# A change to a kernel

A Trainium2 kernel in raw Bass. Each change is traced through the code before it is run; then its result is given, and at the end why.

## The inputs

From the reference program:

~~~python
D_MODEL = 2048
BATCH = 1
SEQ = 256
DEPTH = 2
N_HEADS = 32
HEAD_DIM = 64
SWA_KV_HEADS = 4
SWA_WINDOW = 128
Q_BLOCK = 128
NSA_KV_HEADS = 4
CMP_LEN = 32
CMP_STRIDE = 16
CMP_HIDDEN = 512
SEL_LEN = 64
SEL_TOPK = 16
NSA_WINDOW = 512
D_FF = 5632
CONV_WIDTH = 3
RMS_EPS = 1e-6
MASK_VALUE = -1e30
FORCE_VALUE = 1e30
N_MIXERS = 2
N_SWA_LAYERS = (DEPTH + 1) // 2
N_NSA_LAYERS = DEPTH // 2
SWA_IN = N_HEADS * HEAD_DIM + 2 * SWA_KV_HEADS * HEAD_DIM
NSA_IN = N_HEADS * HEAD_DIM + 6 * NSA_KV_HEADS * HEAD_DIM + 3 * N_HEADS
F32 = jnp.float32
kernel_name = 'hybrid_swa_sink_nsa_convffn'
_drawn_inputs = setup_inputs
def setup_inputs(seed: int = 0) -> dict:
    key = jax.random.key(seed)
    ks = iter(jax.random.split(key, 32))
    def rnd(shape, scale):
        return jax.random.normal(next(ks), shape, jnp.float32) * scale
    HD = N_HEADS * HEAD_DIM
    return {
        'x': rnd((BATCH, SEQ, D_MODEL), 1.0),
        'norm_g': 1.0 + rnd((DEPTH, 4, D_MODEL), 0.02),
        'swa_w_in': rnd((N_SWA_LAYERS, D_MODEL, SWA_IN), D_MODEL ** -0.5),
        'swa_b_in': rnd((N_SWA_LAYERS, SWA_IN), 0.02),
        'swa_sinks': rnd((N_SWA_LAYERS, N_HEADS), 0.5),
        'swa_w_o': rnd((N_SWA_LAYERS, HD, D_MODEL), HD ** -0.5),
        'swa_b_o': rnd((N_SWA_LAYERS, D_MODEL), 0.02),
        'nsa_w_in': rnd((N_NSA_LAYERS, D_MODEL, NSA_IN), D_MODEL ** -0.5),
        'nsa_cmp_pe': rnd((N_NSA_LAYERS, 2, CMP_LEN, HEAD_DIM), 0.1),
        'nsa_cmp_w1': rnd((N_NSA_LAYERS, 2, CMP_LEN * HEAD_DIM, CMP_HIDDEN), (CMP_LEN * HEAD_DIM) ** -0.5),
        'nsa_cmp_b1': rnd((N_NSA_LAYERS, 2, CMP_HIDDEN), 0.02),
        'nsa_cmp_w2': rnd((N_NSA_LAYERS, 2, CMP_HIDDEN, HEAD_DIM), CMP_HIDDEN ** -0.5),
        'nsa_cmp_b2': rnd((N_NSA_LAYERS, 2, HEAD_DIM), 0.02),
        'nsa_w_o': rnd((N_NSA_LAYERS, HD, D_MODEL), HD ** -0.5),
        'ffn_w_gate': rnd((DEPTH, D_MODEL, D_FF), D_MODEL ** -0.5),
        'ffn_w_up': rnd((DEPTH, D_MODEL, D_FF), D_MODEL ** -0.5),
        'ffn_conv_w': rnd((DEPTH, CONV_WIDTH, D_FF), CONV_WIDTH ** -0.5),
        'ffn_conv_b': rnd((DEPTH, D_FF), 0.02),
        'ffn_w_down': rnd((DEPTH, D_FF, D_MODEL), D_FF ** -0.5),
    }
def setup_inputs(seed=0):
    import zlib
    import numpy as np
    out = dict(_drawn_inputs(seed))
    spreads = {}
    factors = {'nsa_cmp_b1': 6.862, 'nsa_cmp_b2': 4.131, 'ffn_conv_b': 3.557}
    for name, (base, spread) in spreads.items():
        noise = np.random.default_rng([zlib.crc32(name.encode()), seed]).standard_normal(out[name].shape)
        drawn = base * np.exp(spread * noise) if base else spread * noise
        out[name] = jnp.asarray(drawn.astype(out[name].dtype))
    for name, factor in factors.items():
        out[name] = (out[name] * factor).astype(out[name].dtype)
    return out
~~~

## The kernel

This version passes the check below. Parts that the changes do not touch are left out, as marked.

~~~python
from contextlib import ExitStack
import numpy as np
import concourse.bass as bass
from concourse import mybir
F32 = mybir.dt.float32
F32R = mybir.dt.float32r
ALU = mybir.AluOpType
ACT = mybir.ActivationFunctionType
P = 128
S = 256
D = 2048
F = 5632
# ... lines 13 to 16 left out
KT = D // P
FT = F // P
UNIT = 512
UT = UNIT // P
NF = F // UNIT
CK = 2
CW = CK * UNIT
RING = 4
CH = KT // CK
CHF = FT // CK
FC = CK * P
# ... lines 28 to 34 left out
TT = S // P
NP = 16
KV0, Q0, O0, FF0, DN0 = 0, 1, 5, 9, 31
KC1, KS1, KW1, WK1, WV1, Q1, O1, FF1, DN1 = 35, 36, 37, 38, 39, 40, 44, 48, 70
# ... lines 39 to 43 left out
TURNED_SUMS = 2
X_BANKS = 3
BLOCKS = 16
LAG = 2
FIRST_SLOT = 3
# ... lines 49 to 58 stand in the diff
CHUNKS = first_chunk(UNITS)
MIXED_AT = first_chunk(KS1)
def used_up(u, c=CH - 1):
    return MIXED_AT + MIXED.index((u, c)) + 1
# ... lines 63 to 66 left out
def halves_before(u):
    without = [b for base in (O0, DN0, O1, DN1) for b in range(base, base + 4)]
# ... lines 69 to 127 left out
def build_program(nc, x, gains, stream, b_in, b_o, sinks, conv, pe, b1, w2, b2k, b2v, w_gates, out):
    with ExitStack() as ctx:
        def sb(name, shape, dt=F32, c=ctx):
            return c.enter_context(nc.sbuf_tensor(name, [P] + shape if isinstance(shape, list) else shape, dt))
        def sem(name):
            return ctx.enter_context(nc.semaphore(name))
        sets = [ctx.enter_context(nc.psum_tensor(f"set{i}", [P, UT, 512], F32)) for i in range(2)]
# ... lines 135 to 137 left out
        norm_banks = [sets[0], sets[1], sets[0], sets[1], sets[1]]
# ... lines 139 to 174 left out
        with ExitStack() as c:
            bo_rows = sb("bo_rows", [D], F32, c)
            gain_rows = sb("gain_rows", [D], F32, c)
# ... lines 178 to 187 left out
        with ExitStack() as c:
            out_f = sb("out_f", [KT, S], F32, c)
        with ExitStack() as c:
# ... lines 191 to 228 left out
            with ExitStack() as c2:
                wg_raw = sb("wg_raw", [KT, 96], F32, c2)
# ... lines 231 to 254 left out
        half_ready, evacuated = sem("half_ready"), sem("evacuated")
        const_in, late_in, filled = sem("const_in"), sem("late_in"), sem("filled")
        gains_in, rows_in, bo_in = sem("gains_in"), sem("rows_in"), sem("bo_in")
        x_in = [sem(f"x_in{c}") for c in range(CH)]
        post_in = sem("post_in")
        rows_turned = sem("rows_turned")
        q_scaled = sem("q_scaled")
# ... lines 262 to 267 stand in the diff
        r_spread, rnorm_ready = sem("r_spread"), sem("rnorm_ready")
        y_first, y_scaled = sem("y_first"), sem("y_scaled")
        y_part_sum, y_part_ready, y_root, y_inverse = sem("y_part_sum"), sem("y_part_ready"), sem("y_root"), sem("y_inverse")
        k_dup_ready, v_turned, v_ready = sem("k_dup_ready"), sem("v_turned"), sem("v_ready")
# ... lines 272 to 293 left out
        out_ready, out_done = sem("out_ready"), sem("out_done")
        diag_part = sem("diag_part")
# ... lines 296 to 300 left out
        def turn_bank(c, kt, t):
            return 2 if c == 0 and kt == 1 else t if c == 0 else c % 2
        def turned_half(n):
            return [norm_banks[n][:, t, t * P:(t + 1) * P] for t in range(TT)]
        def h_before(n):
            return CH * n
# ... lines 307 to 339 left out
        def before_in_set(u):
            for v in range(u - 1, -1, -1):
                if set_of(v) == set_of(u):
                    return v
            return None
        block = ctx.enter_context(nc.Block())
        @block.sync
        def _(sp):
# ... lines 348 to 353 left out
            def x_chunk(c):
                sp.dma_start(xT[:, c * CK:(c + 1) * CK], x[:, c * CK:(c + 1) * CK]).then_inc(x_in[c], 16)
            x_chunk(0)
            for j in range(CK):
                sp.dma_start(raw[:, 0, j * UNIT:(j + 1) * UNIT],
                             stream[0][:, j * UNIT:(j + 1) * UNIT]).then_inc((raw_first, raw_in[0])[j], 16)
            for s in range(1, RING):
                x_chunk(s)
                sp.dma_start(raw[:, s, :], stream[s]).then_inc(raw_in[s], 16)
            for s in range(RING):
                x_chunk(RING + s)
            sp.dma_start(post_sb[:, 0:4], gains.rearrange("p (n two) k -> p n two k", two=2)[:, :, 1]).then_inc(post_in, 16)
            sp.dma_start(post_sb[:, 4], b_o).then_inc(post_in, 16)
            for s in range(RING):
                sp.wait_ge(lo_ready, s + 1)
                sp.dma_start(raw[:, s, :], stream[RING + s]).then_inc(raw_in[s], 16)
            for dst, src in consts:
                sp.dma_start(dst, src).then_inc(const_in, 16)
            turns = stream.rearrange("(n s) p c -> n s p c", s=RING)
            def fetch_run(lo, hi):
                with sp.Fori(0, (hi - lo) // RING) as n:
                    for s in range(RING):
                        sp.wait_ge(lo_ready, n * RING + (lo - RING + s + 1))
                        sp.dma_start(raw[:, s, :], turns[n + lo // RING, s]).then_inc(raw_in[s], 16)
            def fetch_outputs(o):
                for n, (k, c) in enumerate(PAIR_ORDER):
                    g = first_chunk(o) + n
                    sp.wait_ge(lo_ready, g - RING + 1)
                    sp.dma_start(raw[:, g % RING, :], stream[first_chunk(o + k) + c]).then_inc(raw_in[g % RING], 16)
# ... lines 383 to 385 left out
            for n, (u, c) in enumerate(MIXED):
                g = MIXED_AT + n
                sp.wait_ge(lo_ready, g - RING + 1)
                sp.dma_start(raw[:, g % RING, :], stream[first_chunk(u) + c]).then_inc(raw_in[g % RING], 16)
            fetch_run(MIXED_AT + len(MIXED), first_chunk(O1))
            fetch_outputs(O1)
            fetch_run(first_chunk(O1 + 2), CHUNKS)
# ... lines 393 to 399 stand in the diff
            nc.gpsimd.memset(eps[:], EPS).then_inc(filled, 1)
            nc.gpsimd.memset(ident[:], 0.0).then_inc(filled, 1)
            pool.wait_ge(filled, 3)
            nc.gpsimd.affine_select(out=ident[:], in_=ident[:], compare_op=ALU.not_equal, fill=1.0, base=0,
# ... lines 404 to 422 left out
            def bias_tables(layer):
# ... lines 424 to 427 left out
                for i in range(HPG):
                    slope = float(np.exp2(np.float32(-8.0 * (i + 1) / NH)))
                    step(nc.gpsimd.tensor_scalar(bias[:, i, :], dist[:], slope, 1.0, ALU.mult, ALU.mult))
# ... lines 431 to 464 left out
            for layer in range(2):
                if layer == 1:
                    pool.wait_ge(chunk_used, first_chunk(KC1))
# ... lines 468 to 476 left out
                def normalize(m):
# ... lines 478 to 483 left out
                    pool.sem_inc(passed_pool, 1)
                    ends = (0, P, CAUSAL)
                    for h, s in enumerate(pair_heads(layer, m)):
                        i, kind = attention_items(layer)[s]
                        if kind == "swa":
# ... lines 489 to 492 left out
                            nc.gpsimd.tensor_scalar(e[:, P:S], e[:, P:S], recip[:, n, h, 1:2], 1.0, ALU.mult,
                                                    ALU.mult).then_inc(probs_ready, 1)
# ... lines 495 to 507 left out
                def next_bias(m):
# ... lines 509 to 511 left out
                    for h, s in enumerate(pair_heads(layer, m)):
# ... lines 513 to 516 left out
                        pool.sem_inc(passed_pool, 1)
                        t = bias_c[:].rearrange("p a b n -> p (a b n)") if kind == "cmp" else bias[:, i, :]
                        nc.gpsimd.tensor_scalar(t, t, 0.25, 1.0, ALU.mult, ALU.mult).then_inc(bias_ready, 1)
# ... lines 520 to 536 left out
        def _(pe):
            mm = nc.tensor.matmul
            def chunk(c, last_c, g, slot, u, rhs, width, kt0, at, tile_before=None, spread=0, low_ready=0):
                w = width
                for j in range(CK):
# ... lines 542 to 549 left out
                    if first and low_ready:
                        pe.wait_ge(lo_ready, g + 1)
                        for t in range(UT):
                            if t >= CK and set_of(u) == 0:
                                pe.wait_ge(evacuated, UT * (u - 1) + CK * (t - 1))
                            elif at is not None:
                                pe.wait_ge(evacuated, at + t)
# ... lines 557 to 559 left out
                        for t in range(UT):
                            mm(sets[set_of(u)][:, t, w:2 * w], whi[:, slot, t * P:(t + 1) * P], r[:, w:2 * w], start=False,
                               stop=False)
                        continue
                    if u == KV0 and j == 0 and c < last_c:
# ... lines 565 to 572 left out
                        if c == 0:
                            pe.wait_ge(h_ready, 1)
                            pe.wait_ge(lo_ready, 1)
                        continue
                    for t in range(UT + 1):
                        if t < UT:
                            if tile_before and t % CK == 0:
                                tile_before(c * UT + j * CK + t // CK)
                            if c == 0 and j == 0 and at is not None:
                                pe.wait_ge(evacuated, at + t)
# ... lines 583 to 592 left out
                            if t < UT:
                                high(t)
                            if t > 0:
                                last = low(t - 1)
                last.then_inc(chunk_used, 1)
            def unit(u, source, lp=None, width=S, waits=None, tile_before=None, after_chunk=None, spread=0, low_ready=0):
                n = CH
                v = before_in_set(u)
                more_g, more_e = (lp[0] * lp[1], lp[0] * lp[2]) if lp else (0, 0)
                at = None if v is None else more_e + (UT * v + 1)
                for c in range(n):
                    g0 = first_chunk(u) + c
                    if waits:
                        waits(c)
                    chunk(c, n - 1, more_g + g0, g0 % RING, u, lambda kt: source[:, kt, :], width, CK * c, at,
# ... lines 608 to 610 left out
            def token_chunk(u, k, source, c, g, tile_before=None):
# ... lines 612 to 616 left out
                for m, (j, t, i) in enumerate(turns):
                    kt = CK * c + j
                    cols = slice(j * UNIT, (j + 1) * UNIT)
                    if tile_before and m % 3 == 0:
                        tile_before(m // 3)
                    if kt == 0 and i == 0:
                        pe.wait_ge(evacuated, UT * (u if u == O1 else u - 1))
                    if m == 0:
                        pe.wait_ge(lo_ready, g + 1)
                    part = slice(S * (i == 2) + t * P, S * (i == 2) + (t + 1) * P)
                    w = wlo if i == 1 else whi
                    final = kt == CK * n - 1 and i == 2
                    ins = mm(sets[0][:, CK * (k % 2) + t, :], source[:, kt, part], w[:, g % RING, cols],
# ... lines 630 to 644 left out
                                (lambda tile, n=n: before(n * UT + tile)) if n * UT <= LAST_SLOT else None)
            def turn_x(n, c):
                if n == 0:
                    pe.wait_ge(x_in[c], 16)
# ... lines 649 to 655 stand in the diff
                if n == 4 and c >= UT:
                    pe.wait_ge(out_ready, c - UT + 1)
                for kt in range(CK):
                    for t in range(TT):
                        if c == 0 and 1 <= n < 4:
                            if kt == 0 and t == 1:
                                ins.then_inc(x_half_turned, 1)
                                keep_busy(1)
                                pe.wait_ge(x_half, TT * n)
                            if kt == 1 and t == 0:
                                ins.then_inc(x_half_turned, 1)
                                pe.wait_ge(x_ready, CH * (n - 1) + 1)
                        if n == 0:
                            o = norm_banks[n][:, c % X_BANKS, t * S + kt * P:t * S + (kt + 1) * P]
                            src = xT[:, c * CK + kt, t * P:(t + 1) * P]
                        else:
                            o = norm_banks[n][:, c % UT if n == 4 else turn_bank(c, kt, t), kt * S + t * P:kt * S + (t + 1) * P]
                            src = x_sb[:, c, t, kt * P:(kt + 1) * P]
                        ins = nc.tensor.transpose(o, src, ident[:])
                ins.then_inc(x_turned, 1)
            def h_waits(n):
                def waits(c):
                    if n > 0 and c == 0:
                        pe.wait_ge(h_hi_half, n)
# ... lines 680 to 684 left out
                    elif c + 1 < CH:
                        turn_x(n, c + 1)
                    pe.wait_ge(h_ready, h_before(n) + c + 1)
                return waits
# ... lines 689 to 696 stand in the diff
                    mm(sets[1][:, UT - 1, 0:P], ones[:], ident[:], start=True, stop=True)
            def warm_up():
                for _ in range(FIRST_PRODUCTS):
                    mm(sets[1][:, UT - 1, 0:P], ones[:], ones[:], start=True, stop=True)
            def spread_r(n):
                if n == 0:
                    pe.wait_ge(post_in, 32)
                    nc.tensor.transpose(norm_banks[0][0:5 * KT, UT - 1, S:S + P], post_sb[:].rearrange("p a b -> p (a b)"),
                                        ident[:])
                pe.wait_ge(diag_ready, n + 1)
                mm(norm_banks[n][:, UT - 1, 0:S], ones[:], diag[:].rearrange("p a b -> p (a b)"), start=True,
                   stop=True).then_inc(r_spread, 1)
            def q_chunk(u, c, g, banks, tile_before=None):
                slot = g % RING
                for j in range(CK):
                    kt = CK * c + j
                    r = hs[:, kt, :]
                    if kt == KT - 1 or kt == 0 and u > Q1:
# ... lines 715 to 717 left out
                    for n, (t, i) in enumerate(turns):
                        if tile_before and n % 6 == 0:
                            tile_before(c * UT + j * CK + n // 6)
                        if kt == 0 and n == 0:
                            if u in (Q0 + 1, KW1):
                                pe.wait_ge(rnorm_ready, 1 if u < KW1 else 3)
                            if u in (Q0 + 2, Q0 + 3):
                                pe.wait_ge(evacuated, UT * (u - 1))
                            if u in (Q1, Q1 + 1):
                                pe.wait_ge(evacuated, UT * ((KW1 if u == Q1 else KS1) + 1))
                        if kt == 0 and n in (0, 6) and u in (Q1 + 2, Q1 + 3):
                            pe.wait_ge(evacuated, UT * (u - 1) + (2 if n == 0 else 4))
                        if j == 0 and n == 0:
                            pe.wait_ge(lo_ready, g + 1)
                        cols = slice(j * UNIT + t * P, j * UNIT + (t + 1) * P)
                        w = (wlo if i == 2 else whi)[:, slot, cols]
                        ins = mm(sets[0][:, banks[t // 2], (t % 2) * S:(t % 2 + 1) * S], w, r[:, S:2 * S] if i == 1 else r[:, 0:S],
# ... lines 735 to 745 left out
            def attention(layer, host):
# ... lines 747 to 752 left out
                def scores(m, n):
# ... lines 754 to 761 left out
                    if kind == "cmp":
                        for p in range(HPG // 2):
                            pe.wait_ge(evacuated, UT * (q0 + g) + p + 1)
# ... lines 765 to 768 left out
                    if kind == "swa":
                        pe.wait_ge(evacuated, UT * (q0 + g) + i // 2 + 1)
# ... lines 771 to 869 left out
            def compress_chunk(u, c, g):
                n = u - WK1
                if c == 0:
                    pe.wait_ge(block_ready, n + 1)
                    pe.wait_ge(pads_ready, n + 1)
                    pe.wait_ge(evacuated, UT * (KC1 + 1))
# ... lines 876 to 890 left out
            def gate_products(c):
                o = sets[1][0:96, 1, :]
                if c == 0:
                    pe.wait_ge(wg_ready, 1)
                    pe.wait_ge(evacuated, UT * (KC1 + 1))
# ... lines 896 to 955 left out
            for layer in range(2):
# ... lines 957 to 964 left out
                else:
                    turn_x(n, 0)
                    unit(KC1, hs, waits=h_waits(n), tile_before=mid_chunk(n), low_ready=n)
# ... lines 968 to 998 left out
            def tail_tiles(c):
                for kt in range(CK):
                    for t in range(TT):
                        yield (t, slice(kt * P, (kt + 1) * P), sets[1][:, c, kt * S + t * P:kt * S + (t + 1) * P])
# ... lines 1003 to 1016 stand in the diff
        def _(act):
            A = nc.scalar.activation
            def split(g0, more=0, turn=0):
# ... lines 1020 to 1023 left out
                A(whi[:, slot, :], raw[:, slot, :], ACT.Copy).then_inc(hi_ready, 1)
            def loop_terms(lp):
                return (lp[0] * lp[1], lp[0] * (lp[1] // RING * 16), lp[0] * lp[2]) if lp else (0, 0, 0)
            def unit_first_half(u, lp=None, bias_of=None, scale=1.0, width=S, by_tile=False):
# ... lines 1028 to 1030 left out
                if bias_of is None:
                    if scale == 1.0 and not by_tile:
                        A(half[:, st, :, 0:width], sets[st][:, :, 0:width], ACT.Copy).then_inc(half_ready, UT)
                    else:
                        for t in range(UT):
                            A(half[:, st, t, :], sets[st][:, t, 0:S], ACT.Copy, scale=scale).then_inc(half_ready, 1)
                else:
                    for t in range(UT):
                        A(half[:, st, t, :], sets[st][:, t, 0:S], ACT.Identity, bias=bias_of(t),
                          scale=scale).then_inc(half_ready, 1)
            def unit(u, evac, lp=None, done=RING, after_split=None, norm_next=False):
                more, turn, _ = loop_terms(lp)
                n = CHF if (DN0 <= u < DN0 + 4 or u >= DN1) else CH
# ... lines 1044 to 1052 left out
            def load_sqrt():
                A(spare[:], eps[:], ACT.Sqrt)
            def take_root(k):
                act.wait_ge(total_sq, k + 1)
                A(root[:], sq_total[:], ACT.Sqrt, bias=eps[:], scale=1.0 / D).then_inc(root_ready, 1)
            def square_x(n, q):
                if n > 0:
                    act.wait_ge(x_ready, CH * (n - 1) + CK * (q + 1))
                else:
                    act.wait_ge(x_copied, CK * (q + 1))
                for t in range(TT):
                    if q > 0:
                        act.wait_ge(x_squared, 8 * n + 2 * (q - 1) + t + 1)
                    elif n > 0:
# ... lines 1067 to 1072 stand in the diff
                for kt in range(CK):
                    if c == 0 and kt == 0:
# ... lines 1075 to 1080 stand in the diff
                    ins = A(hs[:, c * CK + kt, 0:S], norm_banks[n][:, turn_bank(c, kt, 0), kt * S:(kt + 1) * S], ACT.Copy,
                            scale=g_sb[:, gain, c * CK + kt:c * CK + kt + 1])
                ins.then_inc(h_hi_ready, 1)
            def high_of_x(c):
                act.wait_ge(x_in[c], 16)
                for kt in range(CK):
                    k = c * CK + kt
                    ins = A(hs[:, k, 0:S], xT[:, k, :], ACT.Copy, scale=g_sb[:, 0, k:k + 1])
# ... lines 1089 to 1091 left out
            def bias_kv(which):
                act.wait_ge(summed, which + 1)
                t = (k_raw, v_raw)[which]
                for f in range(2):
                    b = 16 + 2 * which + f
                    A(t[:, 0, f, :], t[:, 0, f, :], ACT.Identity, bias=b_in_sb[:, b:b + 1]).then_inc(kv_biased, 1)
            def split_first():
                for j in range(CK):
                    act.wait_ge((raw_first, raw_in[0])[j], 16)
                    A(whi[:, 0, j * UNIT:(j + 1) * UNIT], raw[:, 0, j * UNIT:(j + 1) * UNIT],
                      ACT.Copy).then_inc((hi_first, hi_ready)[j], 1)
# ... lines 1103 to 1137 left out
            def y_evac(u, n, k):
                biased = O0 <= u < O0 + 4
                def evac():
                    for t in range(TT):
                        act.wait_ge(y_first if t == 0 else chunk_used, 4 * n + k + 1 if t == 0 else end_of(u))
                        src = sets[0][:, CK * (k % 2) + t, :]
                        if biased:
                            act.wait_ge(evacuated, UT * u + CK * (t + 1))
# ... lines 1146 to 1151 left out
                        A(dst, src, ACT.Square, accum_out=sq_y[:, t, k:k + 1]).then_inc(y_squared, 1)
# ... lines 1153 to 1158 left out
            def attention(layer, host):
# ... lines 1160 to 1163 left out
                def copy_turned(m, h):
                    act.wait_ge(probs_turned, item(layer, m, h) + 1)
                    if pair_item(layer, m)[1] == "cmp":
# ... lines 1167 to 1169 left out
                        A(turned_c[:, 0, :], ps_turned[:, 0:S], ACT.Copy).then_inc(turned_copied, 1)
# ... lines 1171 to 1177 left out
                    A(turned[:, n, h, 0:wide], ps_turned[:, 0:wide], ACT.Copy).then_inc(turned_copied, 1)
                def copy_scores(m):
                    g = group_pair(layer, m)[0]
                    act.wait_ge(cmp_scored, g + 1)
                    A(scored_c[:], ps_scores[0][1][:, 0:S], ACT.Copy).then_inc(cmp_copied, 1)
                def exponents(m, h):
                    g, n = group_pair(layer, m)
                    i, kind = attention_items(layer)[attention_pairs(layer)[n][h]]
                    if kind == "cmp":
                        act.wait_ge(cmp_step, g * 6 + 3)
                        A(probs_c[:], probs_c[:], ACT.Exp, scale=-1.0).then_inc(exp_ready, 1)
# ... lines 1189 to 1200 left out
                def pair_high(m):
# ... lines 1202 to 1204 left out
                    A(os_[:, g * 4 + p, 0:S], ps_o[:, 0:S], ACT.Copy).then_inc(o_hi_ready, 1)
                def twin_high(m):
                    act.wait_ge(o_ready, items_through(layer, m + 1))
                    A(os_[:, m:m + 2, 0:S], ps_o[:].rearrange("p (a s) -> p a s", a=2), ACT.Copy).then_inc(o_hi_ready, 2)
# ... lines 1209 to 1251 left out
            for layer in range(2):
# ... lines 1253 to 1264 left out
                def block_high(n):
                    act.wait_ge(block_built, n + 1)
                    A(blocks[n][:, :, 0, 0:GROUPS * NC], block_f[:], ACT.Copy).then_inc(block_hi, 1)
                def gate_weights_high():
                    act.wait_ge(late_in, 64)
                    A(wg_split[:, :, 0, :], wg_raw[:], ACT.Copy).then_inc(wg_hi, 1)
                def copy_z(n):
# ... lines 1272 to 1276 left out
                    A(z_sb[:], sets[1][:, 3 * n, :], ACT.Copy).then_inc(z_ready, 1)
                def copy_gates():
                    act.wait_ge(gate_dot, 1)
                    A(gate_t[0:96, :], sets[1][0:96, 1, 0:S], ACT.Copy).then_inc(gate_half, 1)
# ... lines 1281 to 1288 left out
                def copy_values():
                    for w in range(2):
                        act.wait_ge(v_turned, 2 + w)
                        A(v_nat[:, w].rearrange("p a b -> p (a b)"), sets[1][:, 1 - w, :], ACT.Copy).then_inc(v_ready, 1)
                def after_values():
                    if layer == 0:
                        act.wait_ge(v_turned, 1)
                        A(v_nat[:, 0].rearrange("p a b -> p (a b)"), sets[1][:, 0, :], ACT.Copy).then_inc(v_ready, 1)
# ... lines 1297 to 1309 left out
                    A(vc_all[0:GROUPS * NC, :], ps_o[0:GROUPS * NC, 0:HD], ACT.Copy).then_inc(vc_ready, 1)
                def q_bias(u):
                    if layer == 1:
                        return
                    for t in range(UT):
                        act.wait_ge(prepared, 2)
                        act.wait_ge(q_scaled, UT * (u - Q0) + t + 1)
                        A(qg[:, t, :], qg[:, t, :], ACT.Identity,
                          bias=b_q[:, UT * (u - Q0) + t:UT * (u - Q0) + t + 1]).then_inc(evacuated, 1)
                def copy_repeated():
                    act.wait_ge(vc_rep_done, 1)
                    A(vc_rep[:, 0, :], sets[1][:, 0, 0:GROUPS * HD], ACT.Copy).then_inc(vc_rep_hi, 1)
# ... lines 1322 to 1350 left out
                else:
                    unit(q0, lambda: q_bias(q0), after_split=after_split)
                    act.wait_ge(rows_turned, 1)
                    act.dma_start(rows.rearrange("n (k f) -> (n k) f", f=P), post_rows[0:5 * KT, :]).then_inc(rows_made, 16)
# ... lines 1355 to 1359 left out
                act.dma_start(gain_rows[:], rows[n].partition_broadcast(P)).then_inc(rows_in, 16)
# ... lines 1361 to 1367 left out
                def ffn_pair(ff, lp, f, first=False):
# ... lines 1369 to 1374 left out
                    A(gate[:], gate[:], ACT.Silu).then_inc(gate_ready, 1)
# ... lines 1376 to 1380 left out
                    A(hid[:, bass.ds(f * UT, UT), 0:S], gate[:], ACT.Copy).then_inc(hid_hi, 1)
# ... lines 1382 to 1384 left out
                act.wait_ge(chunk_used, first_chunk(dn))
                act.dma_start(gain_rows[:], rows[n + 1].partition_broadcast(P)).then_inc(rows_in, 16)
                load_sqrt()
                for k in range(4):
# ... lines 1389 to 1398 stand in the diff
            def split(g0, more=0):
                slot = g0 % RING
                dve.wait_ge(hi_ready, more + (g0 + 1))
                V.tensor_tensor(wlo[:, slot, :], raw[:, slot, :], whi[:, slot, :].bitcast(F32),
# ... lines 1403 to 1405 left out
            def unit(u, evac, lp=None, done=RING, after_split=None, norm_next=False):
                more, _ = loop_terms(lp)
                n = CHF if (DN0 <= u < DN0 + 4 or u >= DN1) else CH
# ... lines 1409 to 1417 left out
            def add_halves(u, dst, lp=None, scale=None, width=S):
                _, more_e = loop_terms(lp)
                st = set_of(u)
                for t in range(UT):
                    dve.wait_ge(half_ready, more_e + (halves_before(u) + t + 1))
                    b, h = sets[st][:, t, width:2 * width], half[:, st, t, 0:width]
                    if scale is None:
                        ins = V.tensor_tensor(dst(t), h, b, ALU.add)
                    else:
                        ins = V.scalar_tensor_tensor(dst(t), b, scale, h, ALU.mult, ALU.add)
                    ins.then_inc(evacuated, 1)
# ... lines 1429 to 1438 left out
            def part_of_y(n):
                V.tensor_reduce(y_part[:], sq_y[:, :, 0:3], mybir.AxisListType.X, ALU.add).then_inc(y_part_sum, 1)
                dve.wait_ge(y_part_sum, n + 1)
                V.tensor_scalar(y_part[:], y_part[:], 1.0 / D, EPS, ALU.mult, ALU.add).then_inc(y_part_ready, 1)
# ... lines 1443 to 1446 left out
            def low_of_h(n, gain, c):
                dve.wait_ge(*((h_hi_half, n) if c == 0 else (h_hi_ready, h_before(n) + c + 1)))
                for kt in range(CK):
                    if c == 0 and kt == 1:
                        ins.then_inc(h_half, 1)
                        dve.wait_ge(h_hi_ready, h_before(n) + 1)
                    k = c * CK + kt
                    if k == 0:
                        for t, src in enumerate(turned_half(n)):
                            at_t = slice(t * P, (t + 1) * P)
                            ins = V.scalar_tensor_tensor(hs[:, 0, S:2 * S][:, at_t], src, g_sb[:, gain, 0:1],
                                                         hs[:, 0, at_t].bitcast(F32), ALU.mult, ALU.subtract)
                        continue
                    ins = V.scalar_tensor_tensor(hs[:, k, S:2 * S], norm_banks[n][:, turn_bank(c, kt, 0), kt * S:(kt + 1) * S],
                                                 g_sb[:, gain, k:k + 1], hs[:, k, 0:S].bitcast(F32),
                                                 ALU.mult, ALU.subtract)
                ins.then_inc(h_ready, 1)
# ... lines 1464 to 1467 left out
            def low_of_x(c):
# ... lines 1469 to 1475 left out
                ins.then_inc(h_ready, 1)
            def copy_x(c):
                dve.wait_ge(x_turned, c + 1)
                V.tensor_copy(x_sb[:, c].rearrange("p t f -> p (t f)"), norm_banks[0][:, c % X_BANKS, :]).then_inc(x_copied, 1)
# ... lines 1480 to 1504 left out
            def after_q0_split(c):
# ... lines 1506 to 1511 left out
                if c == RING + 3:
                    dve.wait_ge(const_in, 16 * N_CONST)
                    V.tensor_scalar(b_q[:], b_in_sb[:, 0:16], -HD ** -0.5, None, ALU.mult).then_inc(prepared, 1)
                    V.tensor_scalar(neg_sinks[:], sinks_sb[:], -1.0, None, ALU.mult).then_inc(prepared, 1)
# ... lines 1516 to 1523 left out
            def scale_y(u, n, k, t):
                cols = slice(k * UNIT, (k + 1) * UNIT)
                gain = gain_rows[:, cols].rearrange("p (a f) -> p a f", a=CK)
                part = y[:, CK * k:CK * (k + 1), t, :]
                dve.wait_ge(y_squared, 8 * n + 2 * k + t + 1)
                if O0 <= u < O0 + 4:
                    V.tensor_tensor(part, part, gain, ALU.mult).then_inc(y_scaled, 1)
                    return
                V.tensor_tensor(part, sets[0][:, CK * (k % 2) + t, :].rearrange("p (a f) -> p a f", a=CK), gain,
                                ALU.mult).then_inc(evacuated, CK)
            def y_evac(u, n, k):
                def evac():
# ... lines 1536 to 1539 left out
                    if O0 <= u < O0 + 4:
                        bias_row = bo_rows[:, k * UNIT:(k + 1) * UNIT].rearrange("p (a f) -> p a f", a=CK)
                        for t in range(TT):
                            dve.wait_ge(y_first if t == 0 else chunk_used, 4 * n + k + 1 if t == 0 else end_of(u))
                            V.tensor_tensor(y[:, CK * k:CK * (k + 1), t, :],
                                            sets[0][:, CK * (k % 2) + t, :].rearrange("p (a f) -> p a f", a=CK), bias_row,
                                            ALU.add).then_inc(evacuated, CK)
# ... lines 1547 to 1551 left out
            def add_y(lo, hi, done, by, f=slice(0, FC)):
                for t in range(TT):
                    ins = V.scalar_tensor_tensor(x_sb[:, lo:hi, t, f], y[:, lo:hi, t, f], r_token[:, t:t + 1],
                                                 x_sb[:, lo:hi, t, f], ALU.mult, ALU.add)
                ins.then_inc(done, by)
            def norms(n, u_last, gain, u=None):
                if n == 0:
                    dve.wait_ge(y_scaled, 7)
# ... lines 1560 to 1565 stand in the diff
                    else:
                        dve.wait_ge(evacuated, UT * (u_last + 1))
                if u is None:
                    for t in range(TT):
                        inverse_of_y(n, t)
                        V.tensor_scalar(diag[:, t, :], ident[:], r_token[:, t:t + 1], None, ALU.mult).then_inc(diag_part, 1)
                        ins = V.scalar_tensor_tensor(x_sb[:, 2, t, :], y[:, 2, t, :], r_token[:, t:t + 1], x_sb[:, 2, t, :],
                                                     ALU.mult, ALU.add)
                    ins.then_inc(x_ready, 1)
                    for c in range(3, CH):
# ... lines 1576 to 1581 stand in the diff
                    inverse_of_y(n, t)
# ... lines 1583 to 1598 stand in the diff
                split(g0 + 6)
                low_of_h(n + 1, gain, 5)
                split(g0 + 7)
                token_sum(sq_x, x_squared, 8 * (n + 2))
                low_of_h(n + 1, gain, 6)
                token_inverse(n + 1)
                make_diag()
                low_of_h(n + 1, gain, 7)
            def spread_to_rnorm(n):
                dve.wait_ge(r_spread, n + 1)
                if n == 0:
                    V.tensor_copy(post_rows[0:5 * KT, :], norm_banks[0][0:5 * KT, UT - 1, S:S + P]).then_inc(rows_turned, 1)
                V.tensor_copy(rnorm[:], norm_banks[n][:, UT - 1, 0:S]).then_inc(rnorm_ready, 1)
                dve.wait_ge(rnorm_ready, n + 1)
            def times_r(u, t, k):
                dve.wait_ge(evacuated, UT * (u + 1))
                V.tensor_tensor(t, t, row_of_r(t.shape[1]), ALU.mult).then_inc(summed, 1)
                dve.wait_ge(summed, k)
            def attention(layer, host):
# ... lines 1618 to 1621 left out
                def add_bias(m, h):
# ... lines 1623 to 1641 left out
                    dve.sem_inc(passed_dve, 1)
# ... lines 1643 to 1650 left out
                def reciprocals(m):
# ... lines 1652 to 1654 left out
                    if kind == "cmp":
# ... lines 1656 to 1662 left out
                        V.tensor_tensor(sum_c[:], sum_c[:], gates_c, ALU.mult).then_inc(cmp_step, 1)
                        dve.wait_ge(cmp_step, g * 6 + 6)
                        V.tensor_tensor(probs_c[:], probs_c[:], sum_c[:].unsqueeze(3).to_broadcast([P, TT, HPG, NP]),
                                        ALU.mult).then_inc(cmp_probs, 1)
# ... lines 1667 to 1761 left out
            for layer in range(2):
# ... lines 1763 to 1780 left out
                def read_kv(n):
                    dve.wait_ge(chunk_used, used_up((KS1, KW1)[n]))
                    for k, t in enumerate((k_raw, v_raw)):
                        V.tensor_tensor(t[:, n], sets[0][:, 2 * n + k, :].rearrange("p (f s) -> p f s", f=2), row_of_r(2),
                                        ALU.mult).then_inc(evacuated, 2)
                    dve.wait_ge(evacuated, UT * ((KS1, KW1)[n] + 1))
                    dve.sem_inc(summed, 1)
                def sum_gates():
                    dve.wait_ge(gate_half, 1)
                    V.tensor_tensor(gate_t[0:96, :], gate_t[0:96, :], sets[1][0:96, 1, S:2 * S], ALU.add).then_inc(gate_summed, 1)
# ... lines 1791 to 1948 left out
~~~

## The check

Each version is built for the chip and then run in the instruction-level simulator with its race detector on. The run must end, and the outputs must be finite and agree with the reference within bounds. A version can fail by a data race, a semaphore race, a deadlock, NaN or inf, wrong values, a read of memory that it has not written, or a refusal by the build. The simulator fills memory that was never written with NaN and refuses most reads of bytes that still belong to an earlier tile.

## Change 1, to the kernel above

~~~diff
--- before.py
+++ after.py
@@ -49,10 +49,10 @@
 COMPRESSED, COMPRESSED_TURNED = -1, -2
 LAST_SLOT = 47
 PAIR_ORDER = [(0, c) for c in range(5)] + [(1, 0), (0, 5)] + [(1, c) for c in range(1, 6)] + [(0, 6), (0, 7), (1, 6), (1, 7)]
-IDLE_PRODUCTS = (4, 3)
+IDLE_PRODUCTS = (4, 3, 9)
 BLOCK_SPLITS = (8, 10, 12, 14)
 FIRST_PRODUCTS = 10
-OUT_PARTS = [(0, 4, 2), (4, 8, 4), (8, 12, 6), (12, 14, 7), (14, 15, 8), (15, 16, 9)]
+OUT_PARTS = [(0, 4, 2), (4, 8, 4), (8, 12, 6), (12, 14, 7), (14, 15, 8)]
 def first_chunk(u):
     longer = min(max(u - DN0, 0), 4) + min(max(u - DN1, 0), 4)
     return CH * u + (CHF - CH) * longer
@@ -262,6 +262,7 @@
         rows_made, x_copied, kv_biased = sem("rows_made"), sem("x_copied"), sem("kv_biased")
         prepared = sem("prepared")
         x_half, x_half_turned, h_hi_half, h_half = sem("x_half"), sem("x_half_turned"), sem("h_hi_half"), sem("h_half")
+        last_copied, last_y_copied, last_scaled = sem("last_copied"), sem("last_y_copied"), sem("last_scaled")
         x_ready, x_turned, h_hi_ready, h_ready = sem("x_ready"), sem("x_turned"), sem("h_hi_ready"), sem("h_ready")
         x_squared, y_squared, total_sq = sem("x_squared"), sem("y_squared"), sem("total_sq")
         root_ready, r_ready, diag_ready = sem("root_ready"), sem("r_ready"), sem("diag_ready")
@@ -393,7 +394,9 @@
             for lo, hi, copies in OUT_PARTS:
                 sp.wait_ge(out_ready, copies)
                 sp.dma_start(out[:, lo:hi], out_f[:, lo:hi]).then_inc(out_done, 16)
-            sp.wait_ge(out_done, 16 * len(OUT_PARTS))
+            sp.wait_ge(last_copied, 1)
+            sp.dma_start(out[:, KT - 1:KT], out_f[:, KT - 1:KT]).then_inc(out_done, 16)
+            sp.wait_ge(out_done, 16 * (len(OUT_PARTS) + 1))
         @block.gpsimd
         def _(pool):
             nc.gpsimd.memset(ones[:], 1.0).then_inc(filled, 1)
@@ -649,7 +652,7 @@
                     if c >= X_BANKS:
                         pe.wait_ge(x_copied, c - X_BANKS + 1)
                 elif n < 4 and c == 0:
-                    keep_busy(0)
+                    keep_busy(0 if n > 1 else 2)
                     pe.wait_ge(x_half, TT * (n - 1) + 1)
                 else:
                     pe.wait_ge(x_ready, CH * (n - 1) + c + 1 - (TURNED_SUMS if n == 4 else 0))
@@ -689,8 +692,9 @@
             def mid_chunk(n):
                 def before(tile):
                     if tile == CK:
+                        pe.wait_ge(h_ready, h_before(n) + 1)
+                    if tile == CK + 1:
                         turn_x(n, 1)
-                        pe.wait_ge(h_ready, h_before(n) + 1)
                 return before
             def keep_busy(k):
                 for _ in range(IDLE_PRODUCTS[k]):
@@ -1003,14 +1007,13 @@
             for c in range(TURNED_SUMS):
                 for n, (t, f, o) in enumerate(tail_tiles(c)):
                     mm(o, x_sb[:, c, t, f], ident[:], start=n == 0, stop=False)
-            for half_of in range(TT):
-                pe.wait_ge(diag_part, half_of + 1)
-                for c in range(TURNED_SUMS):
+            for c in range(TURNED_SUMS):
+                for half_of in range(TT):
+                    pe.wait_ge(diag_part, half_of + 1)
                     for n, (t, f, o) in enumerate(tail_tiles(c)):
                         if t == half_of:
                             ins = mm(o, y[:, c, t, f], diag[:, t, :], start=False, stop=n == CK * TT - 1)
-                    if half_of == TT - 1:
-                        ins.then_inc(x_turned, 1)
+                ins.then_inc(x_turned, 1)
             for c in range(TURNED_SUMS, CH):
                 turn_x(4, c)
         @block.scalar
@@ -1067,6 +1070,11 @@
                         act.wait_ge(y_squared, 8 * n - 1 + t)
                     A(unread[:, t, :].rearrange("p (a f) -> p a f", a=CK), x_sb[:, q * CK:(q + 1) * CK, t, :], ACT.Square,
                       accum_out=sq_x[:, t, q:q + 1]).then_inc(x_squared, 1)
+            def copy_last_y(n):
+                A(y[:, 3 * CK:4 * CK, 1, :], sets[0][:, CK + 1, :].rearrange("p (a f) -> p a f", a=CK),
+                  ACT.Copy).then_inc(last_y_copied, 1)
+                act.wait_ge(last_y_copied, 1)
+                act.sem_inc(evacuated, CK)
             def high_of_h(n, gain, c):
                 if c > 0:
                     act.wait_ge(x_turned, CH * n + c + 1)
@@ -1075,6 +1083,8 @@
                         for t, src in enumerate(turned_half(n)):
                             act.wait_ge(x_half_turned, TT * (n - 1) + t + 1)
                             ins = A(hs[:, 0, t * P:(t + 1) * P], src, ACT.Copy, scale=g_sb[:, gain, 0:1])
+                            if t == 0 and n == 3:
+                                copy_last_y(n - 1)
                         ins.then_inc(h_hi_half, 1)
                         act.wait_ge(x_turned, CH * n + 1)
                         continue
@@ -1389,10 +1399,10 @@
                     unit(dn + k, y_evac(dn + k, n + 1, k), norm_next=k == 3)
             for c in range(CH):
                 act.wait_ge(x_turned, CH * 4 + c + 1)
-                for part in [slice(0, CK)] if c < CH - 1 else [slice(0, 1), slice(1, 2)]:
-                    A(out_f[:, c * CK + part.start:c * CK + part.stop, :],
-                      norm_banks[4][:, c % UT, part.start * S:part.stop * S].rearrange("p (a s) -> p a s", s=S),
-                      ACT.Copy).then_inc(out_ready, 1)
+                part = slice(0, CK if c < CH - 1 else 1)
+                A(out_f[:, c * CK:c * CK + part.stop, :],
+                  norm_banks[4][:, c % UT, 0:part.stop * S].rearrange("p (a s) -> p a s", s=S),
+                  ACT.Copy).then_inc(out_ready, 1)
         @block.vector
         def _(dve):
             V = nc.vector
@@ -1560,6 +1570,13 @@
                 else:
                     dve.wait_ge(evacuated, UT * u_last + CK)
                 def last_y():
+                    if n == 2:
+                        part = y[:, 3 * CK:4 * CK, 1, :]
+                        gain_part = gain_rows[:, 3 * UNIT:4 * UNIT].rearrange("p (a f) -> p a f", a=CK)
+                        dve.wait_ge(last_y_copied, 1)
+                        V.tensor_tensor(part, part, gain_part, ALU.mult).then_inc(last_scaled, 1)
+                        dve.wait_ge(last_scaled, 1)
+                        return
                     scale_y(u_last, n, 3, 1)
                     if n == 0:
                         dve.wait_ge(y_scaled, 8)
@@ -1576,6 +1593,8 @@
                         add_y(c, c + 1, x_ready, 1)
                         if c == 4:
                             last_y()
+                    dve.wait_ge(x_turned, CH * 5)
+                    V.tensor_copy(out_f[:, KT - 1, :], norm_banks[4][:, (CH - 1) % UT, S:2 * S]).then_inc(last_copied, 1)
                     return
                 g0 = first_chunk(u)
                 for t in range(TT):
@@ -1583,16 +1602,17 @@
                     V.scalar_tensor_tensor(x_sb[:, 0, t, 0:P], y[:, 0, t, 0:P], r_token[:, t:t + 1], x_sb[:, 0, t, 0:P],
                                            ALU.mult, ALU.add).then_inc(x_half, 1)
                 add_y(0, 1, x_ready, 1, slice(P, FC))
-                last_y()
                 low_of_h(n + 1, gain, 0)
                 add_y(1, 2, x_ready, 1)
-                add_y(2, 4, x_ready, 2)
+                add_y(2, 3, x_ready, 1)
                 low_of_h(n + 1, gain, 1)
+                last_y()
+                add_y(3, 4, x_ready, 1)
+                low_of_h(n + 1, gain, 2)
                 split(g0 + 3)
-                low_of_h(n + 1, gain, 2)
                 add_y(4, 6, x_ready, 2)
+                low_of_h(n + 1, gain, 3)
                 split(g0 + 4)
-                low_of_h(n + 1, gain, 3)
                 add_y(6, 8, x_ready, 2)
                 split(g0 + 5)
                 low_of_h(n + 1, gain, 4)
~~~

### Trace

1. Hunks in order.
- `IDLE_PRODUCTS` gains a third count, 9. `OUT_PARTS` loses (15, 16, 9).
- Three semaphores are added: `last_copied`, `last_y_copied`, `last_scaled`.
- The sync queue stores column block 15 after `last_copied`; the final wait is 16 * 6.
- `turn_x` for n = 1 calls `keep_busy(2)`.
- `mid_chunk` waits on `h_ready` at tile 2 and calls `turn_x(n, 1)` at tile 3.
- The tail matmuls loop c outside and `half_of` inside, on sets[1] banks 0 and 1, with `x_turned` once per c.
- ACT gains `copy_last_y`: sets[0] bank 3 to y[:, 6:8, 1], then `evacuated` += 2, for n == 3.
- ACT's last output copy (c = 7) covers only block 14.
- DVE `last_y` for n == 2 multiplies y in SBUF. At the end DVE copies block 15 from `norm_banks[4]`. `norms` is reordered: `last_y` later, `add_y(2, 4)` cut in two, splits moved.

2. `keep_busy(2)`: index 2 exists and holds 9. It writes sets[1] bank 3, cols 0:128, as `keep_busy(0)` did at the same point of the PE queue. Only the length differs, so no new access arises.

3. `mid_chunk`: in chunk 0, j = 1 gives tile numbers 2 (t = 0) and 3 (t = 2). Does `turn_x(n, 1)` overwrite bank 1 while `turned_half` t = 1 is still read there? `pe.wait_ge(h_ready, h_before(n) + 1)` now comes first, and `h_ready` is incremented after all of `low_of_h(…, 0)`, which itself followed the high copies. Closed. `turn_x(n, 1)` also needs `x_ready` 8(n-1)+2, from `add_y(1, 2)`, which DVE reaches after `low_of_h` 0. That needs only `turn_x(n, 0)`, issued before the unit. No cycle.

4. DVE order in `norms`, run by hand. Low 0, x_ready 2, x_ready 3, low 1 (needs high 1, hence `turn_x(n, 1)` at tile 3), `last_y`, x_ready 4, low 2 (needs `turn_x(n, 2)`, made before chunk 1 and needing x_ready 3), split g0+3, x_ready 6, low 3 (needs `turn_x(n, 3)` before chunk 2, x_ready 4), split g0+4, x_ready 8. PE chunk 3 needs lo g0+4 from split(g0+3), done before low 3. `turn_x(n, 4)` needs chunk 2 issued, whose lo g0+3 is earlier. The counts total 8. `square_x(n, 1)` needs x_ready 8(n-1)+4, now after low 1; where ACT calls it relative to `high_of_h` 1 is left out, so nothing is claimed from it.

5. Does the late `last_y` block PE through `evacuated`? In the low_ready path, a set 0 unit waits `evacuated, UT * (u - 1) + CK * (t - 1)`, at t = 3 the whole previous unit.
- DVE n = 0, next FF0: the `evacuated` increments of O0 come from the bias add in `y_evac`, not from `last_y`, which increments `y_scaled`. Closed.
- DVE n = 1, next KC1: `norm_banks[2]` is sets[0]; products accumulating while sets[0] takes transposes belong in set 1. `last_y` reads sets[0] bank 3, while `turn_bank` gives only 0, 1, 2. `spread_r(2)` uses bank 3, but waits `diag_ready`, which comes later. The definition of `set_of` is left out.
- DVE n = 2, next FF1 = 48: t = 3 waits 4*47+4 = 192. That value now comes from ACT in `copy_last_y`, before `h_hi_half`. Its prerequisite is `x_half_turned` 5, from `turn_x(3, 0)` ahead of FF1. No cycle.

6. `copy_last_y` data. The bank's final product was awaited by ACT's own `y_evac` through `chunk_used`. PE may write bank 3 again only after 192, which ACT adds after `act.wait_ge(last_y_copied, 1)`, so completion is observed. DVE waits `last_y_copied` before multiplying, then `last_scaled` before `add_y(3, 4)` reads y. `gain_rows` columns are 1536:2048, as in `scale_y`.

7. Could the ACT increment of `evacuated` mix with DVE's? DVE reached 190 before entering `norms`. Its next increments, for FF1, wait on `half_ready`, which ACT posts after its `sem_inc`. The order is fixed.

8. Tail matmuls. For c = 0: x_sb products with start at n = 0, then y with diag t = 0 after `diag_part` 1 and t = 1 after 2; the last `ins` carries `x_turned` 33. Then c = 1 gives 34. Each bank has one group with one start. MATMULs complete in order, so the increment is sound. ACT may read bank 0 while PE writes bank 1: different banks.

9. Output counts. ACT increments `out_ready` 8 times. (14, 15, 8) matches the c = 7 copy of block 14. Block 15 is stored after `last_copied`. Six stores give 96. `turn_x(4, 7)` waits `out_ready` 4, for bank 3's former contents. DVE's new SBUF write may share bytes with `gain_rows`, whose last DVE read is the earlier `last_y`, and x_turned 40 depends on that through `x_ready`.

10. The last chunk's PSUM reads. ACT: `act.wait_ge(x_turned, CH * 4 + c + 1)`, for c = 7 that is 40, then it reads `norm_banks[4][:, 7 % 4, 0:S]`, bank 3 of sets[1], all 128 partitions. DVE: `dve.wait_ge(x_turned, CH * 5)`, also 40, then it reads `norm_banks[4][:, (CH - 1) % UT, S:2 * S]`, again bank 3, all partitions. Is either ordered after the other? DVE waits on neither `out_ready` nor any ACT semaphore here; ACT does not wait on `last_copied`, which only the sync queue sees. Both are released by the same increment. Disjoint columns do not help: the Trainium skill's PSUM page says that two engines on one bank and quadrant collide, ScalarE read against VectorE read included, even at disjoint columns, and that readers get wrong data. Before the change both last reads stood on ACT alone.

11. Does the surrounding code avoid such pairs? `low_of_h` waits for `h_hi_half` or `h_hi_ready`, `turn_bank` places the kt = 1 half of chunk 0 in bank 2, and `scale_y` waits `y_squared`. Each shared bank is handed over by a semaphore; bank 3 at the tail is not.

12. Weighing. Bookkeeping, accumulation and the `evacuated` handoff hold on the printed lines. The unseen ACT order of `square_x` leaves a small chance of a hang. The leading finding is the unordered ACT and DVE pair on sets[1] bank 3 after x_turned 40. The forecast is a PSUM bank conflict reported as a data race, with some doubt whether a read against a read is counted.

Verdict before the run: it fails with a data race (chance of passing: 30 in 100).

### Result

The version deadlocked.

~~~text
DeadlockException: Deadlock detected!
simulate(): machine quiescent with 44 timeline(s) still parked — deadlock:
  core 0 I-10750: parked on SemWait { wait: SyncWait { sync_type: semaphore, id: 143, ant_name: Some("x_turned"), wait_mode: sem_ge_imm, wait_value: Some(18), wait_reg: None }, receive_overhead_ns: 8 }
  core 0 I-13226: parked on SemWait { wait: SyncWait { sync_type: semaphore, id: 144, ant_name: Some("h_hi_ready"), wait_mode: sem_ge_imm, wait_value: Some(18), wait_reg: None }, receive_overhead_ns: 7 }
  core 0 I-14661: parked on SemWait { wait: SyncWait { sync_type: semaphore, id: 105, ant_name: Some("lo_ready"), wait_mode: sem_ge_reg, wait_value: None, wait_reg: Some("SP_tmp_192") }, receive_overhead_ns: 0 }
  core 0 I-4928: parked on SemWait { wait: SyncWait { sync_type: semaphore, id: 113, ant_name: Some("evacuated"), wait_mode: sem_ge_imm, wait_value: Some(139), wait_reg: None }, receive_overhead_ns: 29 }
[cut]
~~~

## Trying a fix

The cut message shows `x_turned` 18, `h_hi_ready` 18 and `evacuated` 139. The first two are n = 2, c = 1: ACT's `high_of_h` and DVE's `low_of_h`. Among the printed waits, 139 fits `at + t` with v = 34 (DN0 + 3) and t = 2, so likely PE at KC1's first products; `set_of` is left out. `scale_y(34, 1, 3, 1)` in `last_y` lifts `evacuated` from 138 to 140. The change moved it behind `low_of_h(2, gain, 1)`. That needs `turn_x(2, 1)`, which PE issues only at tile 3, after the 139 wait: a cycle. For n = 0 the bias add raises `evacuated`; for n = 2 ACT does. Only n = 1 must call `last_y` before low 1; its old place already worked. Step 10's unordered tail reads of bank 3 are mended too.

~~~diff
--- before.py
+++ after.py
@@ -1595,4 +1595,5 @@
                             last_y()
                     dve.wait_ge(x_turned, CH * 5)
+                    dve.wait_ge(out_ready, CH)
                     V.tensor_copy(out_f[:, KT - 1, :], norm_banks[4][:, (CH - 1) % UT, S:2 * S]).then_inc(last_copied, 1)
                     return
@@ -1603,9 +1604,12 @@
                                            ALU.mult, ALU.add).then_inc(x_half, 1)
                 add_y(0, 1, x_ready, 1, slice(P, FC))
+                if n == 1:
+                    last_y()
                 low_of_h(n + 1, gain, 0)
                 add_y(1, 2, x_ready, 1)
                 add_y(2, 3, x_ready, 1)
                 low_of_h(n + 1, gain, 1)
-                last_y()
+                if n != 1:
+                    last_y()
                 add_y(3, 4, x_ready, 1)
                 low_of_h(n + 1, gain, 2)
~~~

With n = 1, `evacuated` reaches 140 before low 0, so PE passes 139 and issues `turn_x(2, 1)`. The other two transitions keep the change's order; n = 0 had already run through. `last_y` runs once per n, so counts hold. The tail wait for `out_ready` 8 needs only ACT's eight copies, which do not wait for DVE's copy. The remaining risk is code never reached before: ACT's `copy_last_y` handoff for n = 2 and the tail's shared bytes. Chance of passing: 82 in 100.

The patched version passed the check.

The pass confirms that an early `last_y()` for n = 1 breaks the cycle, which cures the hang. The tail wait was not tested alone, and the patched version was not run on a chip. Given up are the late `last_y()` for n = 1 and the overlap of the two last copies. "Only n = 1 must call `last_y` before low 1" holds while `v = before_in_set(u)` stands: `token_chunk` accumulates in `sets[0]`, so a weaker wait in `unit` might serve instead. That rests on `set_of`, which is left out.

## Why change 1 failed

A wait is unsatisfiable when the increment it lacks stands, in another queue, behind work that its own queue issues only after it. This follows from the code's semaphore arithmetic and in-order queues, so a chip would hang as well. Before the change, `last_y()` stood ahead of `low_of_h(n + 1, gain, 0)`, so the count was complete before DVE needed any transpose from inside `KC1`.

The trace in hindsight. Step 5 failed at n = 1. It placed `KC1` in set 1, then asked only whether the transposes or `spread_r(2)` write the bank that `last_y` reads. It never evaluated `pe.wait_ge(evacuated, at + t)`, although it did the sum for `FF1`. In set 1 the choice is v = 34, giving 137 to 140, or an earlier unit, giving at most 136, already met at 138. Testing v = 34 against DVE's entry count and the new place of `last_y()` shows the hang.

Step 3's "No cycle" looked only at what `turn_x(n, 1)` itself waits for, and step 4 traced low 1 back to it and stopped; both left out this PE wait before tile 3. Step 12 said that the `evacuated` handoff holds, which is false for `KC1`. It laid the remaining chance of a hang on `square_x` alone and forecast a data race, the wrong kind of failure.

Step 10's finding was not reached by the failing run. By the PSUM page of the Trainium skill, the unordered ACT and DVE reads of bank 3 are a real hazard on a chip. The patched version orders them with `dve.wait_ge(out_ready, CH)`; no run shows whether the check would have reported them.

To carry over. When an instruction that increments a semaphore is moved later on one engine, evaluate every wait on that count in the other queues, per unit and tile, and check that none stands ahead of work the mover now needs first.
